# A change to a kernel

A Trainium2 kernel in raw Bass. Each change is traced through the code before it is run; then its result is given, and at the end why.

## The inputs

From the reference program:

~~~python
D_MODEL = 2048
BATCH = 1
SEQ = 512
DEPTH = 1
GRID_W = 64
CTX_LEN = 256
MIX_WIDTH = D_MODEL
HG_WIDTH = MIX_WIDTH // 2
DA_WIDTH = MIX_WIDTH - HG_WIDTH
HG_EXPAND = 128
HG_HEADS = HG_WIDTH // HG_EXPAND
HG_CHUNK = 64
DA_HEAD_DIM = 64
DA_V_DIM = 2 * DA_HEAD_DIM
DA_HEADS = DA_WIDTH // DA_V_DIM
Q_BLOCK = 128
ROPE_BASE = 10000.0
PEER_HEADS = 8
PEER_NKEYS = 128
PEER_EXPERTS = PEER_NKEYS * PEER_NKEYS
PEER_QDIM = 256
PEER_TOPK = 16
PEER_BLOCK = 128
RMS_EPS = 1e-6
IN_WIDTHS = (HG_WIDTH,) * 5 + (DA_WIDTH,) * 3
IN_COLS = sum(IN_WIDTHS)
IN_SPLITS = tuple(int(s) for s in np.cumsum(IN_WIDTHS)[:-1])
kernel_name = 'hybrid_hgrn2_diffattn_peer_block'
F32 = jnp.float32
_drawn_inputs = setup_inputs
def setup_inputs(seed: int = 0) -> dict:
    key = jax.random.key(seed)
    ks = jax.random.split(key, 22)
    L = DEPTH
    def nrm(k, shape, s):
        return jax.random.normal(k, shape, jnp.float32) * s
    return {
        'x': nrm(ks[0], (BATCH, SEQ, D_MODEL), 1.0),
        'c': nrm(ks[1], (BATCH, D_MODEL), 1.0),
        'ctx': nrm(ks[2], (BATCH, CTX_LEN, D_MODEL), 1.0),
        'c_ctx': nrm(ks[3], (D_MODEL,), 1.0),
        'w_ada': nrm(ks[4], (L, D_MODEL, 6 * D_MODEL), 0.5 * D_MODEL ** -0.5),
        'b_ada': nrm(ks[5], (L, 6 * D_MODEL), 0.01),
        'norm1_g': 1.0 + nrm(ks[6], (L, D_MODEL), 0.1),
        'w_in': nrm(ks[7], (L, D_MODEL, IN_COLS), D_MODEL ** -0.5),
        'hg_gamma': nrm(ks[8], (L + 1, 2, HG_WIDTH), 0.5),
        'hg_norm_g': 1.0 + nrm(ks[9], (L, HG_WIDTH), 0.1),
        'da_lambda_q1': nrm(ks[10], (L, DA_HEAD_DIM), 0.1),
        'da_lambda_k1': nrm(ks[11], (L, DA_HEAD_DIM), 0.1),
        'da_lambda_q2': nrm(ks[12], (L, DA_HEAD_DIM), 0.1),
        'da_lambda_k2': nrm(ks[13], (L, DA_HEAD_DIM), 0.1),
        'da_subln_g': 1.0 + nrm(ks[14], (L, DA_WIDTH), 0.1),
        'w_out': nrm(ks[15], (L, MIX_WIDTH, D_MODEL), MIX_WIDTH ** -0.5),
        'norm2_g': 1.0 + nrm(ks[16], (L, D_MODEL), 0.1),
        'peer_w_query': nrm(ks[17], (L, D_MODEL, PEER_HEADS * PEER_QDIM), D_MODEL ** -0.5),
        'peer_sub_keys': nrm(ks[18], (L, PEER_HEADS, 2, PEER_NKEYS, PEER_QDIM // 2), (PEER_QDIM // 2) ** -0.5),
        'peer_u': nrm(ks[19], (L, PEER_EXPERTS, D_MODEL), D_MODEL ** -0.5),
        'peer_v': nrm(ks[20], (L, PEER_EXPERTS, D_MODEL), 0.5),
        'final_norm_g': 1.0 + nrm(ks[21], (D_MODEL,), 0.1),
    }
def setup_inputs(seed=0):
    import zlib
    import numpy as np
    out = dict(_drawn_inputs(seed))
    spreads = {}
    factors = {'b_ada': 3.645,
     'hg_gamma': 6.391,
     'hg_norm_g': 3.222,
     'da_lambda_q1': 8.0,
     'da_lambda_q2': 3.856,
     'da_subln_g': 2.776}
    for name, (base, spread) in spreads.items():
        noise = np.random.default_rng([zlib.crc32(name.encode()), seed]).standard_normal(out[name].shape)
        drawn = base * np.exp(spread * noise) if base else spread * noise
        out[name] = __import__('jax').numpy.asarray(drawn.astype(out[name].dtype))
    for name, factor in factors.items():
        out[name] = (out[name] * factor).astype(out[name].dtype)
    return out
~~~

## The kernel

This version passes the check below. Parts that the changes do not touch are left out, as marked.

~~~python
import math
from contextlib import ExitStack
import numpy as np
import concourse.bass as bass
from concourse import mybir
F32 = mybir.dt.float32
F32R = mybir.dt.float32r
U8 = mybir.dt.uint8
U32 = mybir.dt.uint32
ALU = mybir.AluOpType
ACT = mybir.ActivationFunctionType
AX = mybir.AxisListType
P = 128
D = 2048
KT = D // P
SEQ = 512
CTX = 256
TOK = CTX + SEQ
HEADS = 8
# ... lines 20 to 26 left out
HG_Q, HG_G, DA_Q, HG_FF, HG_FB, HG_I, DA_K, DA_V = range(8)
NT = TOK // P
CT = CTX // P
LT = SEQ // P
# ... lines 31 to 37 left out
def adaln_and_norm(nc, k, dram):
    with ExitStack() as ctx:
        sb = lambda n, s, d=F32: ctx.enter_context(nc.sbuf_tensor(n, s, d))
        pb = lambda n: ctx.enter_context(nc.psum_tensor(n, [P, 512], F32))
# ... lines 42 to 65 left out
        def _(sp):
# ... lines 67 to 72 left out
            with sp.Fori(0, chunks) as i:
# ... lines 74 to 77 left out
        def _(pool):
# ... lines 79 to 81 left out
        def _(act):
# ... lines 83 to 97 left out
            for t in range(KT):
                act.wait_ge(s_xn, t + 1)
                for j, (a, b) in enumerate(((CTX, TOK), (0, CTX))):
# ... lines 101 to 103 left out
        def _(dve):
            dve.sem_inc(s_row, 2)
            dve.wait_ge(s_sig, 1)
            nc.vector.tensor_tensor(k.c_act[:], craw[:], csig[:], ALU.mult).then_inc(s_cact, 1)
            dve.wait_ge(s_rstd, 1)
            for c in range(chunks):
                for t in range(c * KT // chunks, (c + 1) * KT // chunks):
                    nc.vector.tensor_tensor(x[:, t, :], x[:, t, :], rstd[:], ALU.mult).then_inc(s_xn, 1)
# ... lines 112 to 119 left out
            for j in range(2):
                last = nc.vector.scalar_tensor_tensor(gain[:, :, j], mod[:, KT:2 * KT, j], 1.0, g1[:], ALU.add, ALU.mult)
# ... lines 122 to 128 left out
        def _(pe):
            pe.sem_inc(s_adad, 4)
# ... lines 131 to 136 left out
            with pe.Fori(0, chunks // 2) as i:
# ... lines 138 to 150 left out
def input_projection(nc, k, dram):
    with ExitStack() as ctx:
        sb = lambda n, s, d=F32: ctx.enter_context(nc.sbuf_tensor(n, s, d))
        pb = lambda n: ctx.enter_context(nc.psum_tensor(n, [P, 512], F32))
# ... lines 155 to 180 left out
        def _(sp):
            sp.dma_start(b_ada[:], dram["b_ada"][:, ADA1:ADA]).then_inc(s_b, 16)
            with sp.Fori(0, groups) as g:
# ... lines 184 to 189 left out
        def _(act):
            act.sem_inc(s_evl, 4)
            act.sem_inc(s_evc, 2)
            act.sem_inc(s_mod, 1)
            act.sem_inc(s_st[0], 64)
            act.sem_inc(s_st[1], 32)
            act.wait_ge(s_b, 16)
            for a, b, context in loops:
                with act.Fori(a // 2, b // 2) as gg:
                    for q in range(2):
                        g = 2 * gg + q
                        for c in range(4):
                            act.wait_ge(s_st[0], 64 * g + 64)
                            act.wait_ge(s_mm, blocks(g, 3, context) + (c + 1))
                            nc.scalar.activation(out[:, c, :], p_lat[c][:], ACT.Copy).then_inc(s_evl, 1)
                            act.wait_ge(s_evl, 4 * g + (c + 5))
                            act.dma_start(dram["proj_lat"][bass.ds(4 * g + c, 1)].rearrange("a p n -> (a p) n"), out[:, c, :]).then_inc(s_st[0], 16)
                        for c in range(2 if context else 0):
                            act.wait_ge(s_st[1], 32 * (g - lat_groups) + 32)
                            act.wait_ge(s_mm, blocks(g, 3, context) + (c + 5))
                            nc.scalar.activation(out[:, 4 + c, :], p_ctx[c][:], ACT.Copy).then_inc(s_evc, 1)
# ... lines 211 to 214 left out
                        nc.scalar.activation(k.mod2[:, bass.ds(4 * g, 4)], p_mod[:, 0:4], ACT.Copy).then_inc(s_mod, 1)
# ... lines 216 to 218 left out
        def _(dve):
            dve.sem_inc(s_lo, 2)
            dve.sem_inc(s_acc, 8)
            for a, b, context in loops:
                with dve.Fori(a // 2, b // 2) as gg:
                    for q in range(2):
                        for u in range(4):
# ... lines 226 to 232 left out
                            for t in range(4):
# ... lines 234 to 236 left out
                                if u + t == 0:
                                    dve.wait_ge(s_modp, 2 * gg + (q + 1))
                                    nc.vector.tensor_scalar(acc[q][:], w, c, None, ALU.mult).then_inc(s_acc, 1)
                                else:
                                    nc.vector.scalar_tensor_tensor(acc[q][:], w, c, acc[q][:], ALU.mult, ALU.add).then_inc(s_acc, 1)
# ... lines 242 to 245 left out
        def _(pe):
            pe.sem_inc(s_mm, credit)
            pe.sem_inc(s_modp, 2)
            for a, b, context in loops:
                with pe.Fori(a // 2, b // 2) as gg:
# ... lines 251 to 278 left out
def mixers(nc, k, dram):
    with ExitStack() as ctx:
        sb = lambda n, s, d=F32: ctx.enter_context(nc.sbuf_tensor(n, s, d))
        pb = lambda n, w: ctx.enter_context(nc.psum_tensor(n, [P, w], F32))
        sem = lambda n: k.semaphore(nc, n)
        lat = [sb(f"head_lat{s}", [P, 8, SEQ]) for s in range(2)]
        cx = [sb(f"head_ctx{s}", [P, 5, CT, P]) for s in range(2)]
        perm, cos, sin = sb("rope_perm", [P, P]), sb("rope_cos", [P, SEQ]), sb("rope_sin", [P, SEQ])
        masks = sb("level_masks", [P, LEVELS, P], U8)
        gamma, lamv = sb("gamma", [P, 2, 2, HEADS]), sb("lam_vectors", [P, 4, 64])
        hgn, dan = sb("hg_norm_g", [P, HEADS]), sb("da_subln_g", [P, HEADS])
        lb, omlb, gdiff = sb("lower_bound", [P, 2, HEADS]), sb("one_minus_lb", [P, 2, HEADS]), sb("gamma_diff", [P, 2, HEADS])
        lamp, lams, lame, neglam = sb("lam_prod", [P, 2, 64]), sb("lam_sums", [P, 2]), sb("lam_exp", [P, 2]), sb("neg_lam", [P, 1])
        sq, sg = sb("q_sigmoid", [P, SEQ]), sb("g_sigmoid", [P, SEQ])
        f = [sb(f"forget{d}", [P, TOK]) for d in range(2)]
        key = [sb(f"hg_key{d}", [P, TOK]) for d in range(2)]
        lf = [sb(f"log_forget{d}", [P, TOK]) for d in range(2)]
        cum = [sb(f"cum{d}", [P, NT, P + 1]) for d in range(2)]
# ... lines 297 to 303 stand in the diff
        pt = [sb(f"prob_t{s}", [P, TOK]) for s in range(2)]
        sqd, sqh, rd, rh = sb("da_sq", [P, SEQ]), sb("hg_sq", [P, SEQ]), sb("da_rstd", [P, SEQ]), sb("hg_rstd", [P, SEQ])
        lev = [sb(f"level_operands{s}", [P, 2, SEQ]) for s in range(2)]
        mask_in = lev[0][:].rearrange("p a n -> p (a n)")[:, 0:LEVELS * P].rearrange("p (l n) -> p l n", n=P)
        diag, sc = sb("diag_key", [P, SEQ]), sb("intra_scores", [P, SEQ])
        kd = [sb(f"key_decayed{d}", [P, NT, P]) for d in range(2)]
        kdt = [sb(f"key_decayed_t{d}", [P, NT, P]) for d in range(2)]
        qi = [sb(f"query_decayed{d}", [P, LT, P]) for d in range(2)]
        dc = [sb(f"chunk_decay{d}", [P, NT]) for d in range(2)]
        st = [sb(f"states{d}", [P, 5, P]) for d in range(2)]
        hgo = sb("hg_out", [P, SEQ])
        A, B, C, E, F = pb("bank_a", 1024), pb("bank_b", 1024), pb("bank_c", 1024), pb("bank_e", 512), pb("bank_f", 512)
        names = ("const_in lam_steps ready done tctx sig tctx_read rot tlat tlat_read cos f_steps f key lf scan cum q gate "
                 "rope_tmp kq s mx nb e inv p_scaled p tp tp_read pv dsq dss dln drs diag x ex ab lv sc kda qia kde kd qie qi "
                 "turn tkd tkd_read dc u state o hsq hss hln hrs hmul")
# ... lines 319 to 331 stand in the diff
        def cumv(c, L, off, n):
            nb_ = P // (2 * L)
            base = cum[c][:, CT:NT, off:off + 1]
            v = cum[c][:, CT:NT, :]
            if off + P <= P + 1:
                v = cum[c][:, CT:NT, off:off + P].rearrange("p t (b r) -> p t b r", r=2 * L)
                return v[:, :, :, 0:n]
            v = cum[c][:, CT:NT, off - L:off - L + P].rearrange("p t (b r) -> p t b r", r=2 * L)
            return v[:, :, :, L:L + n]
        def halfv(ap, L, second):
            return ap.rearrange("p (t b s j) -> p t b s j", t=LT, s=2, j=L)[:, :, :, second, :]
        @block.sync
        def _(sp):
            for dst, name in ((perm, "rope_perm"), (cos, "rope_cos"), (sin, "rope_sin"),
                              (gamma, "hg_gamma"), (hgn, "hg_norm_g"), (dan, "da_subln_g")):
                sp.dma_start(dst[:], dram[name]).then_inc(z["const_in"], 16)
            sp.dma_start(mask_in, dram["level_masks"]).then_inc(z["const_in"], 16)
# ... lines 349 to 355 stand in the diff
                    sp.dma_start(cx[par][:, a], pc[a, :, :, bass.ds(P * h, P)].rearrange("c p n -> p c n")).then_inc(s_in[par], 16)
        IN = 96
# ... lines 358 to 374 stand in the diff
                    nc.gpsimd.tensor_tensor(halfv(o[:, 0], L, 1), cumv(1, L, L, L), ref[1], ALU.subtract)
# ... lines 376 to 392 stand in the diff
                    nc.scalar.activation(f[d][:, CTX:TOK], lat[par][:, HG_FF + d], ACT.Sigmoid).then_inc(z["sig"], 1)
                W(act, "tctx", 1, h, 1)
# ... lines 395 to 405 stand in the diff
                        if b >= 2:
                            W(act, "tp", 4, h, b - 1)
                        nc.scalar.activation(ex[c][b % 2][:], bank[:, 0:TOK], ACT.Exp, bias=nb[:, 2 * b + c:2 * b + c + 1],
                                             scale=0.125, accum_out=sums[:, 2 * b + c:2 * b + c + 1]).then_inc(z["e"], 1)
                def prob_t(b):
# ... lines 411 to 413 left out
                    nc.scalar.activation(pt[b % 2][:], C[:, 0:TOK], ACT.Copy).then_inc(z["tp_read"], 1)
# ... lines 415 to 423 left out
                nc.scalar.activation(qi[0][:], cum[0][:, CT:NT, 1:P + 1], ACT.Exp).then_inc(z["qie"], 1)
# ... lines 425 to 440 left out
                level(6)
                W(act, "pv", 4, h, 4)
                nc.scalar.activation(sqd[:], E[:], ACT.Square).then_inc(z["dsq"], 1)
# ... lines 444 to 449 stand in the diff
                nc.scalar.activation(rd[:], rd[:], ACT.Exp, scale=-0.5).then_inc(z["drs"], 1)
                W(act, "o", 1, h, 1)
# ... lines 452 to 463 stand in the diff
            v.memset(cum[1][:, :, 0:1], 0.0)
            v.tensor_tensor(gdiff[:], gamma[:, 0], gamma[:, 1], ALU.subtract).then_inc(z["lam_steps"], 1)
            v.tensor_tensor(lamp[:], lamv[:, 0:2], lamv[:, 2:4], ALU.mult).then_inc(z["ready"], 1)
            dve.wait_ge(z["lam_steps"], 2)
            v.tensor_scalar(omlb[:], lb[:], -1.0, 1.0, ALU.mult, ALU.add).then_inc(z["lam_steps"], 1)
            dve.wait_ge(z["ready"], 1)
            v.tensor_reduce(lams[:], lamp[:], AX.X, ALU.add).then_inc(z["lam_steps"], 1)
            dve.wait_ge(z["lam_steps"], 5)
            v.tensor_tensor(neglam[:], lame[:, 1:2], lame[:, 0:1], ALU.subtract).then_inc(z["lam_steps"], 1)
            dve.wait_ge(z["lam_steps"], 6)
# ... lines 474 to 482 stand in the diff
                for d in range(2):
                    col = bass.ds(h, 1)
                    v.tensor_scalar(f[d][:], f[d][:], omlb[:, d, col], lb[:, d, col], ALU.mult, ALU.add).then_inc(z["f_steps"], 1)
                    W(dve, "f_steps", 2, h, d + 1)
# ... lines 487 to 497 stand in the diff
                for d in range(2):
                    W(dve, "lf", 2, h, d + 1)
# ... lines 500 to 505 stand in the diff
                        last = v.tensor_reduce(nmx[:, 2 * b + c:2 * b + c + 1], bank[:, 0:TOK], AX.X, ALU.max, negate=True)
                    last.then_inc(z["mx"], 1)
                    W(dve, "mx", 4, h, b + 1)
                    v.tensor_scalar(nb[:, 2 * b:2 * b + 2], nmx[:, 2 * b:2 * b + 2], 0.125, None, ALU.mult).then_inc(z["nb"], 1)
                def probs(b):
# ... lines 511 to 513 left out
                    v.tensor_tensor(rlam[:, b:b + 1], rinv[:, 2 * b + 1:2 * b + 2], neglam[:], ALU.mult).then_inc(z["inv"], 1)
                    W(dve, "inv", 8, h, 2 * b + 2)
                    v.tensor_scalar(ex[1][b % 2][:], ex[1][b % 2][:], rlam[:, b:b + 1], None, ALU.mult).then_inc(z["p_scaled"], 1)
                    W(dve, "p_scaled", 4, h, b + 1)
                    v.scalar_tensor_tensor(ex[0][b % 2][:], ex[0][b % 2][:], rinv[:, 2 * b:2 * b + 1], ex[1][b % 2][:], ALU.mult, ALU.add).then_inc(z["p"], 1)
                def operands(l):
# ... lines 520 to 522 left out
                    for j in range(2):
                        v.tensor_tensor(halfv(o[:, 0], L, j), halfv(o[:, 0], L, j), halfv(key[j][:, CTX:TOK], L, j), ALU.mult)
                    v.tensor_tensor(o[:, 1], o[:, 1], q[:], ALU.mult).then_inc(z["ab"], 1)
                def collect(l):
                    W(dve, "lv", 8, h, l + 1)
                    if l == 0:
                        v.tensor_copy(sc[:], F[:]).then_inc(z["sc"], 1)
                    else:
                        W(dve, "sc", 8, h, l)
                        dve.sem_inc(z["turn"], 1)
                        v.copy_predicated(sc[:].rearrange("p (t n) -> p t n", t=LT), masks[:, l - 1:l].to_broadcast([P, LT, P]),
                                          F[:].rearrange("p (t n) -> p t n", t=LT)).then_inc(z["sc"], 1)
# ... lines 535 to 546 left out
                for d in range(2):
                    last = v.tensor_tensor(qi[d][:], qi[d][:], q[:].rearrange("p (t n) -> p t n", t=LT), ALU.mult)
                last.then_inc(z["qi"], 1)
                W(dve, "kde", 2, h, 2)
                for d in range(2):
                    v.tensor_tensor(kd[d][:], kd[d][:], key[d][:].rearrange("p (t n) -> p t n", t=NT), ALU.mult).then_inc(z["kd"], 1)
# ... lines 553 to 558 left out
                probs(3)
                collect(5)
                operands(5)
                collect(6)
# ... lines 563 to 568 stand in the diff
                ub = [B[:, 512 + t * P:512 + (t + 1) * P] for t in range(4)] + [A[:, 512 + P:512 + 2 * P]]
                for j in range(5):
                    for d, u, t in ((0, uf[j], j), (1, ub[j], (1, 0, 5, 4, 3)[j])):
                        if j == 0:
                            last = v.tensor_copy(st[d][:, 0], u)
                        else:
                            last = v.scalar_tensor_tensor(st[d][:, j], st[d][:, j - 1], dc[d][:, t:t + 1], u, ALU.mult, ALU.add)
                    last.then_inc(z["state"], 1)
                    if j < 4:
# ... lines 578 to 583 stand in the diff
                W(dve, "gate", 1, h, 1)
                v.tensor_tensor(k.mix[:, bass.ds(h, 1)].rearrange("p a n -> p (a n)"), hgo[:], gate[:], ALU.mult).then_inc(z["done"], 1)
        @block.tensor
# ... lines 587 to 606 stand in the diff
                    for c, bank in enumerate((A, B)):
                        lanes = slice(64 * c, 64 * c + 64)
                        for lo, hi in ((0, 512), (512, TOK)):
                            last = mm(bank[:, lo:hi], qt[lanes, b * P:(b + 1) * P], kt[lanes, lo:hi], start=True, stop=True)
                    last.then_inc(z["s"], 1)
# ... lines 612 to 618 stand in the diff
                        last = tr(C[:, t * P:(t + 1) * P], ex[0][b % 2][:, t * P:(t + 1) * P], k.ident[:])
                    last.then_inc(z["tp"], 1)
# ... lines 621 to 627 stand in the diff
                    if l == 0:
                        W(pe, "diag", 1, h, 1)
                        W(pe, "q", 1, h, 1)
                    else:
                        W(pe, "ab", 7, h, l)
                        W(pe, "sc", 8, h, l)
                    for t in range(LT):
                        w = slice(t * P, (t + 1) * P)
                        a, b_ = (diag[:, w], q[:, w]) if l == 0 else (lev[(l - 1) % 2][:, 0, w], lev[(l - 1) % 2][:, 1, w])
                        last = mm(F[:, w], a, b_, start=True, stop=True)
                    last.then_inc(z["lv"], 1)
                W(pe, "kq", 1, h, 1)
                W(pe, "tctx_read", 1, h, 1)
# ... lines 641 to 659 left out
                for d in range(2):
# ... lines 661 to 665 left out
                    for t in range(NT):
                        last = tr(C[:, t * P:(t + 1) * P], kd[d][:, t], k.ident[:])
                    last.then_inc(z["tkd"], 1)
                W(pe, "dsq", 1, h, 1)
                W(pe, "e", 8, h, 8)
# ... lines 671 to 688 stand in the diff
                W(pe, "hsq", 1, h, 1)
                W(pe, "hmul", 2, h, 1)
                mm(E[:], k.ones[:], sqh[:], start=True, stop=True).then_inc(z["hss"], 1)
def output_and_query(nc, k, dram):
    with ExitStack() as ctx:
        sb = lambda n, s, d=F32: ctx.enter_context(nc.sbuf_tensor(n, s, d))
        pb = lambda n: ctx.enter_context(nc.psum_tensor(n, [P, 512], F32))
# ... lines 696 to 700 left out
        tmp = sb("x_delta", [P, 2, SEQ])
        xsq = sb("x1_sq", [P, 2, SEQ])
        rstd = sb("rstd2", [P, SEQ])
        p_out, p_ss = [pb(f"wo_out{s}") for s in range(4)], pb("ss2")
        names = "in mix_hi mix_lo hi lo mm ev x1 sq sqd ln rstd gain xn h h_hi h_lo qev"
# ... lines 706 to 711 left out
        def _(sp):
            sp.dma_start(k.x[:], dram["x"]).then_inc(z["in"], 16)
            sp.dma_start(g2n[:], dram["norm2_g"]).then_inc(z["in"], 16)
            for w_name, first in (("w_out", 0), ("w_query", G)):
                with sp.Fori(0, G) as g:
# ... lines 717 to 720 left out
        def _(pool):
            pool.wait_ge(z["in"], 32)
            with pool.Fori(0, G) as g:
# ... lines 724 to 729 left out
        def _(act):
            act.sem_inc(z["ev"], 4)
            act.wait_ge(z["in"], 32)
            with act.Fori(0, G) as g:
                for c in range(4):
                    act.wait_ge(z["mm"], 32 * g + (28 + c + 1 + 8))
                    act.wait_ge(z["x1"], 4 * g + c + 1)
                    nc.scalar.activation(tmp[:, c % 2], p_out[c][:], ACT.Copy, scale=k.mod2[:, bass.ds(4 * g + c, 1)]).then_inc(z["ev"], 1)
# ... lines 738 to 749 left out
            with act.Fori(G, 2 * G) as g:
                for c in range(4):
                    act.wait_ge(z["mm"], 32 * g + (28 + c + 1 + 8))
                    act.wait_ge(z["h_lo"], KT)
                    nc.scalar.activation(k.q[:, bass.ds(4 * g + (c - 4 * G), 1)].rearrange("p a n -> p (a n)"), p_out[c][:], ACT.Copy).then_inc(z["ev"], 1)
        @block.vector
        def _(dve):
            v = nc.vector
            dve.sem_inc(z["lo"], 3)
            def split(g, u, j, first):
                n = 8 * first + 2 * u + j
                dve.wait_ge(s_w[u % 2], 32 * g + (32 * first + 16 * (u // 2) + 16))
                dve.wait_ge(z["mm"], 32 * g + (4 * n + 4))
# ... lines 763 to 776 left out
            with dve.Fori(1, G) as g:
# ... lines 778 to 783 left out
            v.scalar_tensor_tensor(gain[:], k.mod2[:, 2 * KT:3 * KT], 1.0, g2n[:], ALU.add, ALU.mult).then_inc(z["gain"], 1)
            dve.wait_ge(z["rstd"], 1)
            for t in range(KT):
                v.tensor_tensor(k.q[:, t], k.x[:, t], rstd[:], ALU.mult).then_inc(z["xn"], 1)
# ... lines 788 to 799 left out
            with dve.Fori(1, G) as g:
# ... lines 801 to 804 left out
        def _(pe):
            pe.sem_inc(z["mm"], 8)
            pe.sem_inc(z["sqd"], 2)
            pe.sem_inc(z["x1"], 2)
            def group(g, first, ready):
                for u in range(4):
                    for j in range(2):
# ... lines 812 to 814 left out
                        for c in range(4):
# ... lines 816 to 822 left out
                            last.then_inc(z["mm"], 1)
# ... lines 824 to 830 left out
            with pe.Fori(2, G) as g:
# ... lines 832 to 835 left out
            with pe.Fori(1, G) as g:
                group(g, G, None)
def retrieval(nc, k, dram):
    with ExitStack() as ctx:
        sb = lambda n, s, d=F32: ctx.enter_context(nc.sbuf_tensor(n, s, d))
        sem = lambda n: k.semaphore(nc, n)
        HJ = 2 * HEADS
# ... lines 843 to 845 left out
        cand = sb("candidates", [P, HEADS, TOPK * TOPK])
        best, ci = sb("best", [P, HEADS, TOPK]), sb("best_index", [P, HEADS, TOPK], U32)
        cab, cabf = sb("pair_index", [P, 2, HEADS * TOPK], U32), sb("pair_index_f", [P, 2, HEADS * TOPK])
        iota16 = sb("iota16", [P, TOPK])
        hot = [sb(f"pick{j}", [P, HEADS * TOPK, TOPK]) for j in range(2)]
        res = sb("picked", [P, 3, HEADS * TOPK])
        gsum, ginv = sb("softmax_sum", [P, HEADS]), sb("softmax_inv", [P, HEADS])
# ... lines 853 to 859 left out
        def _(sp):
# ... lines 861 to 863 left out
        def _(pe):
            pe.wait_ge(z["in"], 32)
            def scores(t):
                for j in range(HJ):
                    half, col = j // HEADS, j % HEADS
# ... lines 869 to 872 left out
                    if col == HEADS - 1:
                        last.then_inc(z["s"], 1)
            pe.sem_inc(z["tr"], 1)
            scores(0)
            for t in range(LT):
                if t + 1 < LT:
# ... lines 879 to 887 left out
        def _(act):
            def evacuate(t, s, first):
                if not first:
                    act.wait_ge(z["i2"], t - 1)
                for half in range(2):
                    act.wait_ge(z["s"], 2 * t + (half + 1))
                    nc.scalar.activation(s_sb[s][:, half * HEADS:(half + 1) * HEADS], ps[half][:].rearrange("p (a n) -> p a n", n=NKEYS),
                                         ACT.Copy).then_inc(z["ev"], 1)
            def finish(t):
# ... lines 897 to 899 left out
                nc.scalar.activation(k.picked[:, :, bass.ds(t * P, P)], pt[:, 0:3 * P].rearrange("p (j n) -> p j n", j=3), ACT.Copy).then_inc(z["tread"], 1)
# ... lines 901 to 909 left out
        def _(dve):
            v = nc.vector
            dve.wait_ge(z["in"], 32)
            def top16(t, tag, n, src, val, idx):
# ... lines 914 to 917 left out
                dve.sem_inc(z["turn"], 1)
# ... lines 919 to 922 left out
                dve.sem_inc(z["turn"], 1)
# ... lines 924 to 927 left out
                dve.sem_inc(z["turn"], 1)
# ... lines 929 to 932 left out
                dve.sem_inc(z["turn"], 1)
# ... lines 934 to 937 left out
                dve.sem_inc(z["turn"], 1)
            with dve.Fori(0, LT // 2) as tt:
                for s in range(2):
                    t = 2 * tt + s
                    dve.wait_ge(z["ev"], 2 * t + 2)
                    dve.sem_inc(z["turn"], 1)
# ... lines 944 to 946 left out
                    shape = [P, HEADS, TOPK, TOPK]
                    v.tensor_tensor(cand[:].rearrange("p h (a b) -> p h a b", a=TOPK),
                                    pair[:, :, 0, :].rearrange("p h (a o) -> p h a o", o=1).to_broadcast(shape),
                                    pair[:, :, 1, :].rearrange("p h (o b) -> p h o b", o=1).to_broadcast(shape), ALU.add).then_inc(z["cand"], 1)
                    dve.wait_ge(z["cand"], t + 1)
                    dve.sem_inc(z["turn"], 1)
# ... lines 953 to 963 left out
                    for j in range(2):
                        v.tensor_tensor(hot[j][:], cabf[:, j].rearrange("p (n o) -> p n o", o=1).to_broadcast(shape),
                                        iota16[:].rearrange("p (o a) -> p o a", o=1).to_broadcast(shape), ALU.is_equal).then_inc(z["eq"], 1)
                    for j in range(2):
# ... lines 968 to 970 left out
                        v.tensor_tensor(by_head, by_head, index.to_broadcast([P, HEADS, TOPK, TOPK]), ALU.mult).then_inc(z["pick"], 1)
# ... lines 972 to 980 left out
                    v.tensor_tensor(w, w, ginv[:].rearrange("p (h o) -> p h o", o=1).to_broadcast([P, HEADS, TOPK]), ALU.mult).then_inc(z["g"], 1)
def gate_matrix(nc, k, dram):
    with ExitStack() as ctx:
        sb = lambda n, s, d=F32: ctx.enter_context(nc.sbuf_tensor(n, s, d))
# ... lines 985 to 992 left out
        z = {n: sem("p5_" + n) for n in ("in", "hot1", "diff2", "hot2", "mm", "ev")}
# ... lines 994 to 997 left out
        def _(sp):
            sp.dma_start(iota[:], dram["iota"]).then_inc(z["in"], 16)
            with sp.Fori(0, SEQ // TB // 2) as b:
                for s in range(2):
                    sp.wait_ge(z["ev"], 2 * QB * b + (QB * (s + 1) + 4))
                    sp.dma_start(dram["gate"][:, :, bass.ds(2 * TB * b + TB * s, TB)].rearrange("a p n -> p a n"), gs[s][:]).then_inc(s_st[s], 16)
            for s in range(2):
                sp.wait_ge(s_st[s], 16 * (SEQ // TB // 2 + 1))
        @block.vector
        def _(dve):
            dve.wait_ge(z["in"], 16)
            with dve.Fori(0, SEQ // 16) as i:
                for s in range(4):
                    dve.wait_ge(z["mm"], 4 * i + s + 1)
# ... lines 1012 to 1018 left out
        def _(pool):
            pool.wait_ge(z["in"], 16)
            with pool.Fori(0, SEQ // 16) as i:
                for s in range(4):
                    pool.wait_ge(z["mm"], 4 * i + s + 1)
# ... lines 1024 to 1028 left out
        def _(pe):
            pe.sem_inc(z["mm"], 4)
            with pe.Fori(0, SEQ // 16) as i:
                for s in range(4):
# ... lines 1033 to 1037 left out
                    last.then_inc(z["mm"], 1)
        @block.scalar
        def _(act):
            act.sem_inc(z["ev"], 4)
            act.sem_inc(s_st[0], 16)
            act.sem_inc(s_st[1], 16)
            with act.Fori(0, SEQ // TB // 2) as b:
                for r in range(2):
                    act.wait_ge(s_st[r], 16 * b + 16)
                    with act.Fori(0, QB // 4) as i:
                        for s in range(4):
                            act.wait_ge(z["mm"], 2 * QB * b + (QB * r + s + 5) + 4 * i)
                            out = gs[r][:, :, bass.ds(16 * i + 4 * s, QUAD)].rearrange("p a n -> p n a")
                            nc.scalar.activation(out, pg[s][:].rearrange("p (n a) -> p n a", n=QUAD), ACT.Copy).then_inc(z["ev"], 1)
def experts(nc, k, dram):
    with ExitStack() as ctx:
        sb = lambda n, s, d=F32: ctx.enter_context(nc.sbuf_tensor(n, s, d))
        pb = lambda n: ctx.enter_context(nc.psum_tensor(n, [P, 512], F32))
# ... lines 1056 to 1078 left out
        def _(sp):
# ... lines 1080 to 1085 left out
            for i, last_pair in pairs(sp):
                for j in range(4):
                    sp.wait_ge(z["v_lo"], 4 * i + (j + 1))
                    sp.dma_start(v_st[j % 2], v_src(i, j)).then_inc(s_v[j % 2], 16)
                    if j < 2:
                        sp.wait_ge(z["ga"], 2 * i + (j + 1))
                        sp.dma_start(gt[j], dram["gate"][bass.ds(2 * i + j, 1)].rearrange("a p n -> (a p) n")).then_inc(s_g[j], 16)
# ... lines 1093 to 1096 left out
        def _(act):
            def u_high(i, j):
                act.wait_ge(s_u[j % 2], 32 * i + 16 * (j // 2) + 16)
                act.wait_ge(z["umm"], 4 * i + (j + 1))
                nc.scalar.activation(u_hi[j][:], u_st[j % 2], ACT.Copy).then_inc(z["u_hi"], 1)
            def v_high(i, j):
                act.wait_ge(s_v[j % 2], 32 * i + 16 * (j // 2) + 16)
                act.wait_ge(z["vmm"], 16 * i + (8 * (j // 2) + 8))
                nc.scalar.activation(v_hi[j][:], v_st[j % 2], ACT.Copy).then_inc(z["v_hi"], 1)
# ... lines 1106 to 1109 left out
            act.sem_inc(z["act"], 2)
# ... lines 1111 to 1122 left out
        def _(dve):
            v = nc.vector
            dve.sem_inc(z["v_lo"], 2)
            dve.sem_inc(z["ga"], 2)
            dve.sem_inc(z["alo"], 2)
            dve.sem_inc(z["ev"], 4)
# ... lines 1129 to 1134 left out
            def weigh(i, a):
# ... lines 1136 to 1138 left out
                v.tensor_tensor(af[a], af[a], gt[a], ALU.mult).then_inc(z["ga"], 1)
# ... lines 1140 to 1145 left out
            for i, last_pair in pairs(dve):
# ... lines 1147 to 1152 left out
                for m in range(KT):
                    dve.wait_ge(z["vmm"], 16 * i + (m + 17))
                    v.scalar_tensor_tensor(k.x[:, m], pv[m % 4][:], k.mod2[:, 3 * KT + m:3 * KT + m + 1], k.x[:, m], ALU.mult, ALU.add).then_inc(z["ev"], 1)
# ... lines 1156 to 1158 left out
        def _(pe):
            pe.sem_inc(z["umm"], 4)
            pe.sem_inc(z["vmm"], 16)
# ... lines 1162 to 1189 left out
def final_norm(nc, k, dram):
    with ExitStack() as ctx:
        sb = lambda n, s, d=F32: ctx.enter_context(nc.sbuf_tensor(n, s, d))
# ... lines 1193 to 1198 left out
        def _(sp):
# ... lines 1200 to 1205 left out
        def _(act):
# ... lines 1207 to 1213 left out
        def _(pe):
# ... lines 1215 to 1219 left out
        def _(dve):
            dve.wait_ge(z["in"], 16)
            dve.wait_ge(z["rstd"], 1)
            for t in range(KT):
                nc.vector.scalar_tensor_tensor(xsq[:, t], k.x[:, t], fg[:, t:t + 1], rstd[:], ALU.mult, ALU.mult).then_inc(z["y"], 1)
# ... lines 1225 to 1238 left out
        sb = lambda n, s, d=F32: ctx.enter_context(nc.sbuf_tensor(n, s, d))
# ... lines 1240 to 1268 left out
def dump(nc, src, dst):
    with nc.semaphore("dump") as s, nc.Block() as block:
        @block.sync
        def _(sp):
# ... lines 1273 to 1287 left out
def rope_tables():
# ... lines 1289 to 1295 left out
    perm = np.zeros((P, P), np.float32)
    perm[partner, feat] = 1.0
    sin = np.where(first[:, None], -np.sin(ang), np.sin(ang))
# ... lines 1299 to 1343 left out
~~~

## The check

Each version is built for the chip and then run in the instruction-level simulator with its race detector on. The run must end, and the outputs must be finite and agree with the reference within bounds. A version can fail by a data race, a semaphore race, a deadlock, NaN or inf, wrong values, a read of memory that it has not written, or a refusal by the build. The simulator fills memory that was never written with NaN and refuses most reads of bytes that still belong to an earlier tile.

## Change 1, to the kernel above

~~~diff
--- before.py
+++ after.py
@@ -297,7 +297,7 @@
         q, gate = sb("hg_query", [P, SEQ]), sb("hg_gate", [P, SEQ])
         kt, qt = sb("da_key", [P, TOK]), sb("da_query", [P, SEQ])
         ropet = sb("rope_tmp", [P, 2, SEQ])
-        iv = sb("i_v_tokens", [P, 2, LT, P])
+        iv = [sb(f"i_v_tokens{s}", [P, 2, LT, P]) for s in range(2)]
         nmx, nb, sums, rinv, rlam = (sb("neg_max", [P, 8]), sb("exp_bias", [P, 8]), sb("exp_sums", [P, 8]),
                                      sb("exp_inv", [P, 8]), sb("lam_inv", [P, 4]))
         ex = [[sb(f"exp{c}_{s}", [P, TOK]) for s in range(2)] for c in range(2)]
@@ -319,13 +319,15 @@
         z = {n: sem("p2_" + n) for n in names.split()}
         s_in = [sem(f"p2_in{s}") for s in range(2)]
         block = ctx.enter_context(nc.Block())
+        CREDITS = {"lv": 1, "o": 1, "s": 4, "gate": 1}
         def heads(eng):
-            with eng.Fori(0, HEADS // 2) as hh:
+            with eng.Fori(0, HEADS // 2 - 1) as hh:
                 for par in range(2):
-                    h = 2 * hh + par
-                    yield hh, h, par
+                    yield hh, 2 * hh + par, par, (hh + (1 if par else 0), 2 * hh + (par + 1), 1 - par)
+            for h in (HEADS - 2, HEADS - 1):
+                yield h // 2, h, h % 2, ((h + 1) // 2, h + 1, (h + 1) % 2) if h + 1 < HEADS else None
         def W(eng, name, per_head, h, n):
-            eng.wait_ge(z[name], per_head * h + n)
+            eng.wait_ge(z[name], per_head * h + (n + CREDITS.get(name, 0)))
         def half(ap, L, second):
             v = ap.rearrange("p (b s j) -> p b s j", s=2, j=L)
             return v[:, :, second, :]
@@ -349,7 +351,7 @@
             sp.dma_start(lamv[:], dram["da_lambda"].to_broadcast([P, 4, 64])).then_inc(z["const_in"], 16)
             pl = dram["proj_lat"].rearrange("(a h) p n -> h p a n", a=8)
             pc = dram["proj_ctx"]
-            for hh, h, par in heads(sp):
+            for hh, h, par, _ in heads(sp):
                 W(sp, "done", 1, h, 1)
                 sp.dma_start(lat[par][:], pl[bass.ds(h, 1)].rearrange("o p a n -> (o p) a n")).then_inc(s_in[par], 16)
                 for a in range(5):
@@ -358,17 +360,18 @@
         @block.gpsimd
         def _(pool):
             pool.wait_ge(z["const_in"], 128)
-            for hh, h, par in heads(pool):
-                W(pool, "done", 1, h, 2)
+            def prologue(hh, h, par):
                 pool.wait_ge(s_in[par], IN * hh + IN)
+                W(pool, "s", 4, h, 0)
                 nc.gpsimd.tensor_tensor(kt[:, CTX:TOK], lat[par][:, DA_K], cos[:], ALU.mult).then_inc(z["cos"], 1)
                 nc.gpsimd.tensor_tensor(qt[:], lat[par][:, DA_Q], cos[:], ALU.mult).then_inc(z["cos"], 1)
+            prologue(0, 0, 0)
+            for hh, h, par, after in heads(pool):
                 W(pool, "cum", 2, h, 2)
                 for l in range(LEVELS):
                     L = P >> (l + 1)
                     nb_ = P // (2 * L)
-                    if l >= 2:
-                        W(pool, "lv", 8, h, l)
+                    W(pool, "lv", 8, h, l)
                     o = lev[l % 2]
                     ref = [cumv(c, L, L, 1).to_broadcast([P, LT, nb_, L]) for c in range(2)]
                     nc.gpsimd.tensor_tensor(halfv(o[:, 0], L, 0), ref[0], cumv(0, L, 1, L), ALU.subtract)
@@ -376,17 +379,20 @@
                     nc.gpsimd.tensor_tensor(halfv(o[:, 1], L, 0), ref[1], cumv(1, L, 0, L), ALU.subtract)
                     nc.gpsimd.tensor_tensor(halfv(o[:, 1], L, 1), cumv(0, L, L + 1, L), ref[0], ALU.subtract).then_inc(z["x"], 1)
                     if l == 1:
+                        W(pool, "o", 1, h, 0)
                         nc.gpsimd.tensor_tensor(kd[0][:], cum[0][:, :, P:P + 1].to_broadcast([P, NT, P]), cum[0][:, :, 1:P + 1], ALU.subtract).then_inc(z["kda"], 1)
                         nc.gpsimd.tensor_tensor(qi[1][:], cum[1][:, CT:NT, P:P + 1].to_broadcast([P, LT, P]), cum[1][:, CT:NT, 0:P], ALU.subtract).then_inc(z["qia"], 1)
+                if after:
+                    prologue(*after)
         @block.scalar
         def _(act):
             act.wait_ge(z["lam_steps"], 1)
             nc.scalar.activation(lb[:], gdiff[:], ACT.Sigmoid).then_inc(z["lam_steps"], 1)
             act.wait_ge(z["lam_steps"], 4)
             nc.scalar.activation(lame[:], lams[:], ACT.Exp).then_inc(z["lam_steps"], 1)
-            for hh, h, par in heads(act):
-                W(act, "done", 1, h, 2)
+            def gates(hh, h, par):
                 act.wait_ge(s_in[par], IN * hh + IN)
+                W(act, "gate", 1, h, 0)
                 nc.scalar.activation(sq[:], lat[par][:, HG_Q], ACT.Sigmoid).then_inc(z["sig"], 1)
                 nc.scalar.activation(sg[:], lat[par][:, HG_G], ACT.Sigmoid).then_inc(z["sig"], 1)
                 for d in range(2):
@@ -395,11 +401,15 @@
                 for d in range(2):
                     nc.scalar.activation(f[d][:, 0:CTX], C[:, d * CTX:(d + 1) * CTX], ACT.Sigmoid).then_inc(z["sig"], 1)
                 nc.scalar.activation(kt[:, 0:CTX], C[:, 2 * CTX:3 * CTX], ACT.Copy).then_inc(z["tctx_read"], 1)
+            def logs(hh, h, par):
                 W(act, "tlat", 1, h, 1)
-                nc.scalar.activation(iv[:], C[:].rearrange("p (a t n) -> p a t n", a=2, n=P), ACT.Copy).then_inc(z["tlat_read"], 1)
+                nc.scalar.activation(iv[par][:], C[:].rearrange("p (a t n) -> p a t n", a=2, n=P), ACT.Copy).then_inc(z["tlat_read"], 1)
                 for d in range(2):
                     W(act, "f", 2, h, d + 1)
                     nc.scalar.activation(lf[d][:], f[d][:], ACT.Ln).then_inc(z["lf"], 1)
+            gates(0, 0, 0)
+            logs(0, 0, 0)
+            for hh, h, par, after in heads(act):
                 def exps(b):
                     for c, bank in enumerate((A, B)):
                         W(act, "nb", 4, h, b + 1)
@@ -444,6 +454,8 @@
                 for d in range(2):
                     W(act, "tkd", 2, h, d + 1)
                     nc.scalar.activation(kdt[d][:], C[:, 0:TOK].rearrange("p (t n) -> p t n", n=P), ACT.Copy).then_inc(z["tkd_read"], 1)
+                if after:
+                    gates(*after)
                 W(act, "dss", 1, h, 1)
                 nc.scalar.activation(rd[:], A[:, 0:SEQ], ACT.Ln, bias=k.eps[:], scale=1.0 / P).then_inc(z["dln"], 1)
                 W(act, "dln", 1, h, 1)
@@ -452,12 +464,15 @@
                 nc.scalar.activation(sqh[:], F[:], ACT.Square).then_inc(z["hsq"], 1)
                 W(act, "hss", 1, h, 1)
                 nc.scalar.activation(rh[:], E[:], ACT.Ln, bias=k.eps[:], scale=1.0 / P).then_inc(z["hln"], 1)
+                if after:
+                    logs(*after)
                 W(act, "hln", 1, h, 1)
                 nc.scalar.activation(rh[:], rh[:], ACT.Exp, scale=-0.5).then_inc(z["hrs"], 1)
         @block.vector
         def _(dve):
             v = nc.vector
             dve.sem_inc(z["done"], 2)
+            dve.sem_inc(z["gate"], 1)
             dve.wait_ge(z["const_in"], 128)
             v.tensor_copy(masks[:], mask_in)
             v.memset(cum[0][:, :, 0:1], 0.0)
@@ -474,9 +489,7 @@
             v.tensor_scalar(neglam[:], neglam[:], -LAM_INIT, None, ALU.add).then_inc(z["lam_steps"], 1)
             v.tensor_scalar(dan[:], dan[:], 1.0 - LAM_INIT, None, ALU.mult).then_inc(z["lam_steps"], 1)
             dve.wait_ge(z["lam_steps"], 8)
-            for hh, h, par in heads(dve):
-                W(dve, "done", 1, h, 2)
-                dve.wait_ge(s_in[par], IN * hh + IN)
+            def forget(hh, h, par):
                 W(dve, "sig", 6, h, 1)
                 v.tensor_tensor(q[:], lat[par][:, HG_Q], sq[:], ALU.mult).then_inc(z["q"], 1)
                 W(dve, "sig", 6, h, 6)
@@ -487,11 +500,12 @@
                     v.tensor_scalar(key[d][:], f[d][:], -1.0, 1.0, ALU.mult, ALU.add).then_inc(z["key"], 1)
                     W(dve, "key", 2, h, d + 1)
                     v.tensor_scalar(f[d][:], f[d][:], 2.0 ** -63, None, ALU.max).then_inc(z["f"], 1)
+            def rotate_and_scan(hh, h, par):
                 W(dve, "rot", 2, h, 2)
-                for j, bank in enumerate((E, F)):
-                    v.tensor_tensor(ropet[:, j], bank[:], sin[:], ALU.mult).then_inc(z["rope_tmp"], 1)
+                v.tensor_tensor(ropet[:], C[:].rearrange("p (j n) -> p j n", j=2), sin[:].rearrange("p (o n) -> p o n", o=1).to_broadcast([P, 2, SEQ]),
+                                ALU.mult).then_inc(z["rope_tmp"], 1)
                 W(dve, "cos", 2, h, 2)
-                W(dve, "rope_tmp", 2, h, 2)
+                W(dve, "rope_tmp", 1, h, 1)
                 v.tensor_tensor(kt[:, CTX:TOK], kt[:, CTX:TOK], ropet[:, 0], ALU.add)
                 v.tensor_tensor(qt[:], qt[:], ropet[:, 1], ALU.add).then_inc(z["kq"], 1)
                 v.tensor_tensor(diag[:], key[0][:, CTX:TOK], key[1][:, CTX:TOK], ALU.add).then_inc(z["diag"], 1)
@@ -500,6 +514,9 @@
                     for t in range(NT):
                         last = v.tensor_tensor_scan(cum[d][:, t, 1:P + 1], k.ones[:], lf[d][:, t * P:(t + 1) * P], 0.0, ALU.mult, ALU.add)
                     last.then_inc(z["cum"], 1)
+            forget(0, 0, 0)
+            rotate_and_scan(0, 0, 0)
+            for hh, h, par, after in heads(dve):
                 def maxima(b):
                     W(dve, "s", 4, h, b + 1)
                     for c, bank in enumerate((A, B)):
@@ -563,6 +580,8 @@
                 operands(6)
                 collect(7)
                 v.scalar_tensor_tensor(gate[:], lat[par][:, HG_G], hgn[:, bass.ds(h, 1)], sg[:], ALU.mult, ALU.mult).then_inc(z["gate"], 1)
+                if after:
+                    forget(*after)
                 W(dve, "u", 1, h, 1)
                 W(dve, "dc", 2, h, 2)
                 uf = [B[:, t * P:(t + 1) * P] for t in range(4)] + [A[:, 512:512 + P]]
@@ -578,6 +597,8 @@
                         W(dve, "state", 5, h, j + 1)
                 W(dve, "drs", 1, h, 1)
                 v.scalar_tensor_tensor(k.mix[:, bass.ds(h + HEADS, 1)].rearrange("p a n -> p (a n)"), E[:], dan[:, bass.ds(h, 1)], rd[:], ALU.mult, ALU.mult).then_inc(z["hmul"], 1)
+                if after:
+                    rotate_and_scan(*after)
                 W(dve, "hrs", 1, h, 1)
                 v.tensor_tensor(hgo[:], F[:], rh[:], ALU.mult).then_inc(z["hmul"], 1)
                 W(dve, "hmul", 2, h, 2)
@@ -587,20 +608,32 @@
         def _(pe):
             mm, tr = nc.tensor.matmul, nc.tensor.transpose
             pe.wait_ge(z["const_in"], 128)
-            for hh, h, par in heads(pe):
-                W(pe, "done", 1, h, 2)
+            pe.sem_inc(z["lv"], 1)
+            pe.sem_inc(z["o"], 1)
+            pe.sem_inc(z["s"], 4)
+            def context_transposed(hh, h, par):
                 pe.wait_ge(s_in[par], IN * hh + IN)
                 for j, part in enumerate((0, 1, 3)):
                     for t in range(CT):
                         last = tr(C[:, (j * CT + t) * P:(j * CT + t + 1) * P], cx[par][:, part, t], k.ident[:])
                 last.then_inc(z["tctx"], 1)
-                mm(E[:], perm[:], lat[par][:, DA_K], start=True, stop=True).then_inc(z["rot"], 1)
-                mm(F[:], perm[:], lat[par][:, DA_Q], start=True, stop=True).then_inc(z["rot"], 1)
+            def latents_rotated(hh, h, par):
+                W(pe, "tctx_read", 1, h, 1)
+                mm(C[:, 0:SEQ], perm[:], lat[par][:, DA_K], start=True, stop=True).then_inc(z["rot"], 1)
+                mm(C[:, SEQ:2 * SEQ], perm[:], lat[par][:, DA_Q], start=True, stop=True).then_inc(z["rot"], 1)
+            def latents_transposed(hh, h, par):
                 W(pe, "tctx_read", 1, h, 1)
                 for j, part in enumerate((HG_I, DA_V)):
                     for t in range(LT):
                         last = tr(C[:, (j * LT + t) * P:(j * LT + t + 1) * P], lat[par][:, part, t * P:(t + 1) * P], k.ident[:])
                 last.then_inc(z["tlat"], 1)
+            def start(*head):
+                latents_transposed(*head)
+                W(pe, "tlat_read", 1, head[1], 1)
+                latents_rotated(*head)
+            context_transposed(0, 0, 0)
+            start(0, 0, 0)
+            for hh, h, par, after in heads(pe):
                 def scores(b):
                     if b >= 1:
                         W(pe, "e", 8, h, 2 * b)
@@ -612,7 +645,7 @@
                 def transpose_probs(b):
                     W(pe, "p", 4, h, b + 1)
                     if b == 0:
-                        W(pe, "tlat_read", 1, h, 1)
+                        W(pe, "rope_tmp", 1, h, 1)
                     else:
                         W(pe, "tp_read", 4, h, b)
                     for t in range(NT):
@@ -621,7 +654,7 @@
                 def attend(b):
                     W(pe, "tp_read", 4, h, b + 1)
                     for t in range(NT):
-                        vt = cx[par][:, 4, t] if t < CT else iv[:, 1, t - CT]
+                        vt = cx[par][:, 4, t] if t < CT else iv[par][:, 1, t - CT]
                         last = mm(E[:, b * P:(b + 1) * P], vt, pt[b % 2][:, t * P:(t + 1) * P], start=t == 0, stop=t == NT - 1)
                     last.then_inc(z["pv"], 1)
                 def level(l):
@@ -671,18 +704,22 @@
                 mm(A[:, 0:SEQ], k.ones[:], sqd[:], start=True, stop=True).then_inc(z["dss"], 1)
                 level(7)
                 W(pe, "tkd_read", 2, h, 2)
+                if after:
+                    context_transposed(*after)
                 for j in range(5):
                     for d, t in ((0, j), (1, (1, 0, 5, 4, 3)[j])):
-                        vt = cx[par][:, 2, t] if t < CT else iv[:, 0, t - CT]
+                        vt = cx[par][:, 2, t] if t < CT else iv[par][:, 0, t - CT]
                         out = B[:, d * 512 + j * P:d * 512 + (j + 1) * P] if j < 4 else A[:, 512 + d * P:512 + (d + 1) * P]
                         last = mm(out, kdt[d][:, t], vt, start=True, stop=True)
                 last.then_inc(z["u"], 1)
+                if after:
+                    start(*after)
                 W(pe, "sc", 8, h, 8)
                 W(pe, "qi", 1, h, 1)
                 W(pe, "state", 5, h, 5)
                 for t in range(LT):
                     w = slice(t * P, (t + 1) * P)
-                    mm(F[:, w], iv[:, 0, t], sc[:, w], start=True, stop=False)
+                    mm(F[:, w], iv[par][:, 0, t], sc[:, w], start=True, stop=False)
                     mm(F[:, w], st[0][:, t + 1], qi[0][:, t], start=False, stop=False)
                     last = mm(F[:, w], st[1][:, LT - t], qi[1][:, t], start=False, stop=True)
                 last.then_inc(z["o"], 1)
~~~

### Trace

1. Diff, hunk by hunk.
- `iv` becomes two `[P,2,LT,P]` buffers, indexed by `par`: 4096 B more per partition.
- `CREDITS` adds to every `W` on `lv`, `o`, `s`, `gate`. `heads` becomes `Fori(0, 3)` with two parities, then static h = 6, 7, and yields an `after` tuple.
- sync: unpacking only.
- gpsimd: `prologue` (writes `kt`, `qt`) is hoisted and run for the next head at the body's end. `done` wait removed; waits on `s`, on `lv` for every l, and on `o` added.
- scalar: `gates` (sq, sg, f, kt context) runs for the next head after `tkd_read`. `logs` (iv, lf) runs for the next head after `hln`'s increment.
- vector: `forget` of the next head runs after `gate`, and `rotate_and_scan` after the first `hmul`. The rope product reads C in one instruction, so `rope_tmp` is 1 per head. `gate` gets credit 1.
- tensor: credits `lv` 1, `o` 1, `s` 4. Rotations move from E/F to C. `context_transposed` of the next head runs after `tkd_read`, and `start` of the next head between `u` and the `o` matmuls.

2. Head indices. For hh=0, par=0, after = (0, 1, 1). For hh=0, par=1, after = (1, 2, 0). For hh=2, par=1, after = (3, 6, 0). Static h=6 gives (3, 7, 1) and h=7 gives None. All eight heads appear once, and the `s_in[par]` wait is 96*hh+96 with the correct hh. This closes.

3. Space. The visible mixer buffers come to about 163,300 B after the growth, `k.mix` adds 32,768 B, and the identity and ones tiles add about 1 KiB. That is about 197,000 B of the roughly 208 KiB usable. `k`'s remaining tiles are not printed. PSUM is unchanged: three 1024-wide and two 512-wide tensors, eight banks.

4. Are the credits consistent? `lv` starts at 1. `W(pool, "lv", 8, 0, 0)` asks for 1 and passes. l=1 asks for 2, which is level(0) done. For head 1, l=0 asks for 9, which is all eight levels of head 0, the last of them reading `lev[0]`. `s` starts at 4: the prologue of head 1 asks for 4*1+4=8, the four scores of head 0, the last readers of `kt` and `qt`. `gate` starts at 1: gates(1) asks for 2, head 0's gate, the last reader of `sg`. `o` starts at 1: pool for head 1 asks for 2, the last reader of `qi[1]`. Each credit matches its waits.

5. Does the initial pipeline for head 0 run? PE issues context_transposed(0), `tctx`=1. Scalar `gates(0,0,0)` passes `s_in[0]`>=96 and `gate`>=1, reads C and sets `tctx_read`=1. PE `start(0,0,0)` transposes into C, `tlat`=1, then waits `tlat_read`>=1. Scalar goes straight from gates to `logs(0,0,0)`, waits `tlat`>=1, copies C to `iv[0]` and sets `tlat_read`=1. PE then rotates into C[0:512] and C[512:1024], one bank each. Vector reads both after `rot`>=2. The product's shapes agree: `[P,2,SEQ]` against `sin` broadcast, with C as its only PSUM input. `transpose_probs(0)` waits `rope_tmp`>=1 before overwriting C. Head 0 enters its body cleanly.

6. Is the early `forget` of head 1 safe against head 0? It overwrites `q`, `key` and `f`. PE's read of `q` is level(0), ordered through `lv`. The vector readers of `q` and `key` (`diag`, operands, qi, kd) come before vector's `gate` increment, which scalar's gates(1) waits for before it raises the `sig` that forget(1) waits for. The remaining `o` matmuls read `sc`, `st`, `qi`, `iv`, not `q`. This closes.

7. C at the end of head 0: PE waits `tkd_read`>=2 before context_transposed(1). Scalar reaches `gates(1)` after its second tkd copy. It waits `gate`>=2, which vector raises after collect(7). Level(7) is issued by PE before its `tkd_read` wait, so no circle arises. Scalar then waits `tctx`>=2, which context_transposed(1) supplies, and sets `tctx_read`=2.

8. Can `start` of head 1 complete on PE? After `u`, PE runs `start(0, 1, 1)`. `latents_transposed` waits `tctx_read`>=2, satisfied by step 7, and raises `tlat` to 2. Next is `W(pe, "tlat_read", 1, head[1], 1)`, with head[1]=1: `tlat_read`>=2. The value is 1, from `logs(0,0,0)`. The only increment is the activation copy to `iv[par]` inside `logs`, so `logs(0, 1, 1)` on scalar must run.

9. Where is scalar? After `gates(0, 1, 1)` it goes through, in program order:
- `W(act, "dss", 1, 0, 1)`: dss>=1. PE issued this before level(7), so it passes.
- Ln, `dln`, Exp, `drs`=1.
- `W(act, "o", 1, h, 1)` with h=0 and credit 1: `o`>=2.
- Square of F, then `W(act, "hss", 1, h, 1)`, then Ln into `rh`.
- only then `logs(*after)`.

`o` holds 1, from `pe.sem_inc(z["o"], 1)`. Its second increment is `last.then_inc(z["o"], 1)` on head 0's final F matmul, which PE issues after `start(*after)`.

10. The circle: PE holds at `tlat_read`>=2, ahead of the `o` matmuls in its stream. Scalar holds at `o`>=2, ahead of `logs` in its stream. Could the o credit let scalar through? The initial 1 is cancelled by the +1 in `W`, so 2 is needed and 1 is present. Could another engine raise either? Every printed line raising `o` is on PE and every one raising `tlat_read` is in `logs`. PE's ability to pull LDWEIGHTS ahead does not move matmuls or waits: the Trainium skill's TensorE page says matmuls stay in program order. `hss` is a second arc of the same kind, since scalar needs it before `logs` and PE issues it after `o`.

11. Do the others break it? Vector, after the states and the first `hmul`, enters `rotate_and_scan(1)` and waits `rot`>=4. It has 2, because the rotations follow PE's blocked wait. Vector stops too. Gpsimd finishes the prologue of head 1 and waits for `cum` of head 1. Sync waits for `done` of head 0. Every engine is held.

12. Another place: vector's `hgo` read of F comes after `diag` of the next head is signalled, while level(0) of that head writes F. Whether level(0) follows something that vector signals after `hgo` depends on the omitted call order of PE. That is only reachable in head 1, after the stop in head 0.

13. Weighing: the first fault is the circle `tlat_read` (PE) against `o` (scalar) in head 0. It depends on program order alone and so holds on every schedule. The possible F overlap lies beyond it, and nothing traced in head 0 shows an earlier race or bad value. The expected result is a hang during the first head of the mixers.

Verdict before the run: it deadlocks (chance of passing: 2 in 100).

### Result

The version deadlocked.

~~~text
DeadlockException: Deadlock detected!
simulate(): machine quiescent with 10 timeline(s) still parked — deadlock:
  Core 0: PE waits for ACT, ACT waits for PE.
  The program has branches, so an instruction said to be still to come may never run.
  Core 0: PE is stuck at I-4611 (EventSemaphore, just before kernel.py:622): p2_tlat_read (Sem150) is 1 and must be >= 2. ACT I-3103 (Activation, kernel.py:406) would add 1, but comes 3 instructions after I-3099, where ACT is stuck; 2 more instructions would add to it.
  Core 0: ACT is stuck at I-3099 (Activation, kernel.py:464): p2_o (Sem194) is 1 and must be >= 2. PE I-4632 (Matmult, kernel.py:724) would add 1, but comes 16 instructions after I-4611, where PE is stuck; 3 more instructions would add to it.
  Core 0: DVE is stuck at I-3715 (TensorTensor, kernel.py:505): p2_rot (Sem148) is 2 and must be >= 4. PE I-4612 (Matmult, kernel.py:622) would add 1, but comes 1 instruction after I-4611, where PE is stuck; 5 more instructions would add to it.
  Core 0: PL is stuck at I-9198 (FusedRegOps, just before kernel.py:377): p2_cum (Sem157) is 2 and must be >= 4. DVE 
~~~

## Trying a fix

Steps 8 to 10 found this circle: PE holds at `p2_tlat_read` 1 of 2, whose increment `logs(*after)` supplies, while ACT holds at `p2_o` 1 of 2, raised by PE's final F matmul. DVE's `p2_rot` 2 of 4 follows from it, and the message is cut after DVE. The F overlap of step 12 is closed as well.

~~~diff
--- before.py
+++ after.py
@@ -461,10 +461,10 @@
                 W(act, "dln", 1, h, 1)
                 nc.scalar.activation(rd[:], rd[:], ACT.Exp, scale=-0.5).then_inc(z["drs"], 1)
+                if after:
+                    logs(*after)
                 W(act, "o", 1, h, 1)
                 nc.scalar.activation(sqh[:], F[:], ACT.Square).then_inc(z["hsq"], 1)
                 W(act, "hss", 1, h, 1)
                 nc.scalar.activation(rh[:], E[:], ACT.Ln, bias=k.eps[:], scale=1.0 / P).then_inc(z["hln"], 1)
-                if after:
-                    logs(*after)
                 W(act, "hln", 1, h, 1)
                 nc.scalar.activation(rh[:], rh[:], ACT.Exp, scale=-0.5).then_inc(z["hrs"], 1)
@@ -660,4 +660,5 @@
                 def level(l):
                     if l == 0:
+                        W(pe, "done", 1, h, 2)
                         W(pe, "diag", 1, h, 1)
                         W(pe, "q", 1, h, 1)
~~~

`logs` of the next head now needs only `tlat` and `f`, both raised before PE or DVE depends on head h's `o`, so `tlat_read`, the rotations, `o` and `hss` follow in turn. `level(0)` of a head waits until `hgo` of the previous head has read F; `done` starts at 2, so head 0 passes. No count or buffer changes. The remaining risk is an unordered access in left-out lines that the removed head-start waits covered. Chance of passing: 84 in 100.

The patched version passed the check.

The run confirms that moving `logs(*after)` ahead of ACT's `o` wait removes the circle; the patched version was not run on a chip. The patch cures the fault and keeps the hoisted work. It gives up having ACT's Square of F ahead of `logs`. The `done` wait in `level(0)` covers F, was not tested alone, and also waits for the `k.mix` product after `hgo`, which is more than F needs.

## Why change 1 failed

An increment behind a blocked wait on its own engine cannot come until that wait passes, so hoisted work may not wait ahead of an increment that its supplier must receive first. The rule comes from the message and the code. The Trainium skill's page on hangs lists unsatisfiable waits as a cause, so a chip would hang too (not run). Before the change all this work served the current head, and no next-head wait stood before `o`.

The trace in hindsight. The forecast was right. Steps 8 to 10 decided it, and they hold: each increment stood behind the other engine's wait. Step 11 holds for the `rot` wait on vector and the `cum` wait on gpsimd, both of which the message prints. Steps 3 and 6 lean partly on lines left out. Step 12 leaves the F overlap open because PE's call order is not printed, and the runs do not settle it. The patched version guards it: `W(pe, "done", 1, h, 2)` asks for 3 at head 1, which is the initial 2 and head 0's `done`, raised after the `hgo` read of F.

To carry over. When next-iteration work is hoisted into the current body on several engines, write each engine's waits and increments in program order and check that no hoisted wait stands before an increment which the engine supplying it must first receive.
